# A change to a kernel

A Trainium2 kernel in raw Bass. Each change is traced through the code before it is run; then its result is given, and at the end why.

## The inputs

From the reference program:

~~~python
D_MODEL = 1024
BATCH = 1
SEQ = 512
DEPTH = 2
N_META = 16
NORM_EPS = 1e-6
SSM_D_INNER = 2 * D_MODEL
SSM_HEAD_DIM = 64
SSM_HEADS = SSM_D_INNER // SSM_HEAD_DIM
SSM_GROUPS = 4
SSM_HEADS_PER_GROUP = SSM_HEADS // SSM_GROUPS
SSM_STATE = 128
SSM_CONV = 4
SSM_CHUNK = 256
SSM_CONV_DIM = SSM_D_INNER + 2 * SSM_GROUPS * SSM_STATE
SSM_IN_DIM = SSM_D_INNER + SSM_CONV_DIM + SSM_HEADS
SB_HEAD_DIM = 64
SB_HEADS = D_MODEL // SB_HEAD_DIM
SB_WIDTH = SB_HEADS * SB_HEAD_DIM
SB_Q_BLOCK = 128
D_FF = 256 * ((8 * D_MODEL // 3 + 255) // 256)
FFN_CONV = 3
CHUNK = 64
LEFT_CHUNKS = 8
BAND = LEFT_CHUNKS + 1
ATTN_HEAD_DIM = 64
ATTN_HEADS = D_MODEL // ATTN_HEAD_DIM
MAX_REL = 256
DN_HEAD_DIM = 128
DN_HEADS = D_MODEL // DN_HEAD_DIM
DN_WIDTH = DN_HEADS * DN_HEAD_DIM
CONV_K = 4
D_FF_2 = 4 * D_MODEL
EPS = 1e-6
N_MIXERS = 2
N_ATTN_LAYERS = (DEPTH + 1) // 2
N_DN_LAYERS = DEPTH // 2
_drawn_inputs = setup_inputs
def setup_inputs(seed=0):
    out = dict(first_inputs(seed))
    for name, value in second_inputs(seed + 1).items():
        if name != "x":
            out[name + "_2"] = value
    return out
def setup_inputs(seed=0):
    import zlib
    import numpy as np
    out = dict(_drawn_inputs(seed))
    spreads = {}
    factors = {'kv_norm': 4.79,
     'sb_norm': 8.0,
     'ffn_norm': 2.884,
     'ffn_conv_b': 2.796,
     'attn_norm_2': 8.0,
     'attn_rel_bias_2': 4.111,
     'dn_norm_2': 3.619,
     'dn_head_norm_2': 6.276,
     'mlp_norm_2': 3.118,
     'final_norm_2': 2.872}
    for name, (base, spread) in spreads.items():
        noise = np.random.default_rng([zlib.crc32(name.encode()), seed]).standard_normal(out[name].shape)
        drawn = base * np.exp(spread * noise) if base else spread * noise
        out[name] = jnp.asarray(drawn.astype(out[name].dtype))
    for name, factor in factors.items():
        out[name] = (out[name] * factor).astype(out[name].dtype)
    return out
~~~

## The kernel

This version passes the check below. Parts that the changes do not touch are left out, as marked.

~~~python
from contextlib import ExitStack
import concourse.bass as bass
from concourse import mybir
F32 = mybir.dt.float32
F32R = mybir.dt.float32r
ACT = mybir.ActivationFunctionType
ALU = mybir.AluOpType
AX = mybir.AxisListType.X
P = 128
D = 1024
KT = D // P
META = 16
# ... lines 13 to 73 left out
def build_program(nc, slabs, params, x_in, rel_in, consts_in, out):
    ctx = ExitStack()
    with ctx:
        sems = {}
        def S(name):
            if name not in sems:
                sems[name] = ctx.enter_context(nc.semaphore(name))
            return sems[name]
# ... lines 82 to 129 left out
        ps = ctx.enter_context(nc.psum_tensor("ps", [P, 8, 512], F32))
# ... lines 131 to 141 left out
        def col(name, k=0, rows=slice(0, P)):
            return par[rows, PARAM_AT[name] + k:PARAM_AT[name] + k + 1]
# ... lines 144 to 157 left out
        def slab_hi(act, s, i=0):
            n = s + AHEAD
            act.wait_ge(S(f"w_loaded{n % RING}"), 16 * (n // RING + 1) + 16 * i)
            act.activation(w_high[:, n % RING, :], w_raw[:, n % RING, :], ACT.Copy).then_inc(S("w_hi"), 1)
        def slab_lo(dve, s, i=0):
            n = s + AHEAD
            dve.wait_ge(S("w_hi"), n + 1 + 4 * i)
            dve.tensor_tensor(w_low[:, n % RING, :], w_raw[:, n % RING, :],
                              w_high[:, n % RING, :].bitcast(F32), ALU.subtract).then_inc(S("w_lo"), 1)
# ... lines 167 to 216 left out
        def blocks_pe(pe, s, bank, hi, lo, b0, b1, k0, start, stop, T=LA):
# ... lines 218 to 267 left out
        def split_hi(act, n, xi, kt, gain, T, gk=0):
            sem, v = after_residual(n, kt)
            act.wait_ge(sem, v)
            act.activation(xh[:, kt, 0:T], hv(kt, T), ACT.Copy, scale=gain_col(gain, gk + kt))\
               .then_inc(S("x_hi"), 1)
        def split_lo(dve, xi, kt, gain, T, gk=0):
            dve.wait_ge(S("x_hi"), KT * xi + kt + 1)
            dve.scalar_tensor_tensor(xl[:, kt, 0:T], hv(kt, T), gain_col(gain, gk + kt),
                                     xh[:, kt, 0:T].bitcast(F32), ALU.mult, ALU.subtract).then_inc(S("x_lo"), 1)
# ... lines 277 to 309 left out
        def residual_act(act, name, T, n=None, split=None, join=False, first=0):
            s0, kgs = SLAB0[name], KGS[name]
            for u in range(KT):
# ... lines 313 to 322 left out
                elif n == 9:
# ... lines 324 to 329 left out
                    act.activation(hv(u, T), hv(u, T), ACT.Copy, scale=col("final_norm_2", u)).then_inc(S("y_gain"), 1)
# ... lines 331 to 375 left out
        def ffn_dve(dve, layer, n, split):
# ... lines 377 to 380 left out
            for r, k in enumerate(FFN_ROUNDS):
# ... lines 382 to 385 left out
                def hid_lo(q, i):
                    dve.wait_ge(S("mid_hi"), mid0 + q + 1 + 2 * i)
                    dve.tensor_tensor(tile_of(ml, q + 2 * i, TD), t1[:, q, 0:TD], tile_of(mh, q + 2 * i, TD).bitcast(F32),
                                      ALU.subtract).then_inc(S("mid_lo"), 1)
# ... lines 390 to 410 left out
        def ffn_act(act, layer, n, n_next, split):
# ... lines 412 to 415 left out
            for r, k in enumerate(FFN_ROUNDS):
# ... lines 417 to 421 left out
                def body(j, i):
# ... lines 423 to 429 left out
                    else:
                        act.wait_ge(S("hidden"), g0 + q + 1 + 2 * i)
                        act.activation(tile_of(mh, q + 2 * i, TD), t1[:, q, 0:TD], ACT.Copy).then_inc(S("mid_hi"), 1)
# ... lines 433 to 440 left out
        def mlp_dve(dve, layer, n, split):
            stats_dve(dve, n)
            for r in range(MT // KT):
                name = f"mlp{layer}_up{r}"
                mid0, u0 = MID0[f"mlp{layer}"] + KT * r, 32 * layer + KT * r
                def hid_lo(j, i):
                    dve.wait_ge(S("mid_hi"), mid0 + j + 1 + 4 * i)
                    dve.wait_ge(S("squared"), u0 + j + 1 + 4 * i)
                    dve.tensor_tensor(ml[:, bass.ds(j + 4 * i, 1), 0:SEQ].rearrange("p a t -> p (a t)"),
                                      t2[:, j % 2, 0:SEQ],
                                      mh[:, bass.ds(j + 4 * i, 1), 0:SEQ].rearrange("p a t -> p (a t)").bitcast(F32),
                                      ALU.subtract).then_inc(S("mid_lo"), 1)
# ... lines 453 to 524 left out
        def vtok_pe(pe, src, T, sem, base, first, bank=4):
# ... lines 526 to 535 left out
        def vtok_dve(dve, dst, T, first, bank=4):
# ... lines 537 to 603 left out
        def ssd_pe(pe):
# ... lines 605 to 640 left out
            def prep(g, k):
# ... lines 642 to 648 left out
                elif k == BT:
                    for c in range(3):
                        mm = pe.transpose(ps[:, b, P * c:P * c + P], bc_t[:, g, P * c:P * c + P], ident[:])
                elif k < U:
# ... lines 653 to 660 left out
            def y_pair(p):
# ... lines 662 to 667 left out
                both = [(64 * z, 64 * (e + z), 2 * p + z) for z in range(2)]
                for i in range(4):
                    for po, d, hh in both:
                        pe.matmul(ps[po:po + 64, Y_BANK, P * i:P * i + P], x_tok[:, g % 2, i, d:d + 64],
                                  dec[:, hh % 4, P * i:P * i + P], start=True, stop=True, skip_group_check=True)
                for po, d, hh in both:
                    pe.matmul(ps[po:po + 64, Y_BANK + 1, 0:META], x_tok[:, g % 2, 3, d:d + 64], ext[:, hh, :],
                              start=True, stop=False, skip_group_check=True)
                for po, d, hh in both:
# ... lines 677 to 756 left out
        def ssd_act(act):
# ... lines 758 to 788 left out
            def pick_pair(p):
                op = act.activation(pick2[:, p % 2, :].rearrange("p (a n) -> p a n", a=2),
                                    pick_r[:, 2 * p:2 * p + 2].rearrange("p (a o) -> p a o", o=1).to_broadcast((P, 2, 64)),
                                    ACT.Copy)
# ... lines 793 to 809 left out
            def group_hi(g, f):
                t = 4 * g + f
                act.wait_ge(S("hg_full"), t + 1)
                act.activation(hg_hi[:, t, :], X[:, t, :], ACT.Copy).then_inc(S("hg_hi"), 1)
            def take_prep(g, k):
# ... lines 815 to 818 left out
                elif k == BT:
                    dst, src = bc_t[:, g, 0:3 * P], ps[:, b, 0:3 * P]
                elif k < U:
# ... lines 822 to 825 left out
                act.activation(dst, src, ACT.Copy).then_inc(S("ssd_prep_taken"), 1)
# ... lines 827 to 834 left out
            for j in range(XT):
                if j:
                    slab_hi(act, Z0 + j)
                if j == 2:
# ... lines 839 to 841 left out
                    for rows, k in ((R32, 0), (R_LO, SSM_HEADS), (R_NONE, 0)):
                        act.activation(pick_r[rows, :], ident[rows, k:k + SSM_HEADS], ACT.Copy)
                    act.activation(sel_r[:], ident, ACT.Copy).then_inc(S("ssd_split"), 1)
                if j == 7:
                    act.wait_ge(S("ssd_scan"), 1)
                    act.activation(a_two[R2, :], a_rows[R2, :], ACT.Copy)
# ... lines 848 to 900 left out
        def ssd_dve(dve):
# ... lines 902 to 915 left out
            def decay_rows():
# ... lines 917 to 929 left out
                dve.tensor_scalar(later_r[:], causal, 1.0, BIG, ALU.subtract, ALU.mult).then_inc(S("ssd_split"), 1)
# ... lines 931 to 937 left out
            def source():
                dve.wait_ge(S("ssd_split"), 3)
                dve.tensor_tensor(source_rows, a_rows[R32, :], ln_rows, ALU.subtract)
                dve.tensor_tensor(a_two[R_LO, :], a_rows[R_LO, :], a_two[R_LO, :].bitcast(F32), ALU.subtract)\
                   .then_inc(S("ssd_split"), 1)
            def tokens():
# ... lines 944 to 950 left out
                dve.tensor_tensor(w_tok[:].rearrange("p c h -> p (c h)"), ps[:, 6, 160:256],
                                  a_tok[:, 0:3, :].rearrange("p c h -> p (c h)"), ALU.subtract)
                for t, n, i in ((ext, P, 3), (corner, META, 4)):
                    dve.tensor_tensor(t[0:n, :, :], ps[0:n, 5, :].rearrange("p (h t) -> p h t", h=SSM_HEADS),
                                      a_tok[0:n, i, :].rearrange("p (h o) -> p h o", o=1)
                                      .to_broadcast((n, SSM_HEADS, META)), ALU.subtract)
# ... lines 957 to 1006 left out
            def group_lo(g, f):
                t = 4 * g + f
                dve.wait_ge(S("hg_hi"), t + 1)
                dve.tensor_tensor(hg_lo[:, t, :], X[:, t, :], hg_hi[:, t, :].bitcast(F32),
                                  ALU.subtract).then_inc(S("hg_lo"), 1)
# ... lines 1012 to 1067 left out
            for w in range(SSM_HEADS - FIRST_OUT, 4 * KT):
# ... lines 1069 to 1074 left out
                elif w == 19:
# ... lines 1076 to 1079 left out
                elif w == 20:
                    group_lo(last, 2)
                    group_lo(last, 3)
                elif w > 3 * KT:
# ... lines 1084 to 1156 left out
        def sb_pe(pe):
            gemm(pe, "k", xh, xl, LA, ready=(S("x_lo"), 16), norm=2)
            def v_half(f, half, bank):
                s = SV + 2 * f
                if half == 0:
# ... lines 1162 to 1164 left out
                    elif f > 1:
# ... lines 1166 to 1287 left out
        def sb_act(act):
            stats_act(act, 2, LA)
            for j in range(KT):
# ... lines 1291 to 1295 left out
                act.activation(mh[:, j, :], h[:, j, :], ACT.Copy, scale=col("sb_norm", j)).then_inc(S("x_hi"), 1)
# ... lines 1297 to 1323 left out
            def softplus_hi(hh):
                if hh:
                    act.wait_ge(S("sb_sums"), 3 * hh)
                for k in range(3):
                    act.wait_ge(S("sb_masked"), 3 * hh + k + 1)
                    for high, o, e, part in SP_SPLIT:
                        if part == k:
                            op = act.activation(high, sp_t[:, hh % 2, o:e], ACT.Copy)
                    op.then_inc(S("sb_sp_hi"), 1)
            def out_hi(hh):
                po, b0 = 64 * (hh % 2), sb_base(hh)
                act.wait_ge(S("sb_values"), hh + 1)
                for bk, c, l0, m in O_PIECES:
                    op = act.activation(o_hi[po:po + 64, hh // 2, l0:l0 + m], ps[po:po + 64, b0 + bk, c:c + m], ACT.Copy)
                op.then_inc(S("sb_o_hi"), 1)
            act.activation(tri_r[:], neg_tri, ACT.Copy).then_inc(S("sb_tri"), 1)
# ... lines 1340 to 1354 left out
        def sb_dve(dve):
            stats_dve(dve, 2)
            for j in range(KT):
# ... lines 1358 to 1360 left out
                dve.scalar_tensor_tensor(ml[:, j, :], h[:, j, :], col("sb_norm", j), mh[:, j, :].bitcast(F32),
                                         ALU.mult, ALU.subtract).then_inc(S("x_lo"), 1)
# ... lines 1363 to 1392 left out
            def softplus_lo(hh):
                for k in range(3):
# ... lines 1395 to 1397 left out
                    for high, o, e, part in SP_SPLIT:
                        if part == k:
                            op = dve.tensor_tensor(sp_lo[:, hh % 2, o:e], sp_t[:, hh % 2, o:e], high.bitcast(F32), ALU.subtract)
                    op.then_inc(S("sb_sp_lo"), 1)
            def out_lo(hh):
                po, b0 = 64 * (hh % 2), sb_base(hh)
                dve.wait_ge(S("sb_o_hi"), hh + 1)
                for bk, c, l0, m in O_PIECES:
                    op = dve.tensor_tensor(o_lo[po:po + 64, hh // 2, l0:l0 + m], ps[po:po + 64, b0 + bk, c:c + m],
                                           o_hi[po:po + 64, hh // 2, l0:l0 + m].bitcast(F32), ALU.subtract)
# ... lines 1408 to 1430 left out
            for hh in range(NH):
# ... lines 1432 to 1442 left out
                elif hh % 2:
# ... lines 1444 to 1547 left out
        def rel_pe(pe):
# ... lines 1549 to 1632 left out
            for hh in range(NH):
                if hh + 1 < NH:
                    scores(hh + 1)
                for k in range(3):
# ... lines 1637 to 1643 left out
                    elif k == 1:
# ... lines 1645 to 1648 left out
                        elif hh % 2:
# ... lines 1650 to 1653 left out
        def rel_act(act):
# ... lines 1655 to 1664 left out
            def take_t(hh):
# ... lines 1666 to 1668 left out
                act.activation(probT[:, hh % 2, 0:512], ps[:, 3, :], ACT.Copy).then_inc(S("rel_ta"), 1)
            def out_hi(p):
                act.wait_ge(S("rel_values"), p + 1)
                act.activation(mh[:, p, 0:SEQ], ps[:, O_BANK, :], ACT.Copy).then_inc(S("rel_o_hi"), 1)
# ... lines 1673 to 1690 left out
        def rel_dve(dve):
            slab_lo(dve, SR)
            join_dve(dve)
            def take_unit(n):
# ... lines 1695 to 1699 left out
                elif kind == 1:
# ... lines 1701 to 1742 left out
            def out_lo(p):
                dve.wait_ge(S("rel_o_hi"), p + 1)
                dve.tensor_tensor(ml[:, p, 0:SEQ], ps[:, O_BANK, :], mh[:, p, 0:SEQ].bitcast(F32),
                                  ALU.subtract).then_inc(S("rel_o"), 1)
# ... lines 1747 to 1770 left out
            for hh in range(NH):
# ... lines 1772 to 1787 left out
                elif hh % 2:
# ... lines 1789 to 1806 left out
        CH = 4
        take = scratch("dn_", A0, A_SIZE)
        k_tok = take("k_tok", CH, D)
        big = [take(f"big{i}", CH, P) for i in range(8)]
        t1a = [sb(f"dn_t{i}", CH, P, at=at) for i, at in enumerate(
            [T1_AT, T1_AT + 2048, T2_AT, T2_AT + 2048, PAD_AT, PAD_AT + 2048, CACC_AT, CACC_AT + 2048])]
        take_c = scratch("dnc_", C0, C_SIZE)
        big += t1a + [take_c("c0", CH, P), take_c("c1", CH, P)]
# ... lines 1815 to 1818 left out
        gc_tok = take_b("gc_tok", CH, DH)
        be_tok = take_b("be_tok", CH, DH)
        nbe_tok = take_b("nbe_tok", CH, DH)
        glast = [take_b(f"glast{z}", CH) for z in range(2)]
        eglast = [take_b(f"eglast{z}", CH) for z in range(2)]
        kfac = [take_b(f"kfac{z}", CH) for z in range(2)]
        dneg = take_b("dneg", 1)
        KB, QG, BV, DM, LT, PM, XM, XTM, KD = range(9)
# ... lines 1827 to 1847 left out
        HALF_P = P // 2
        DN_TOP, DN_LOW = slice(0, HALF_P), slice(HALF_P, P)
        DN_PARTS = 2
        DN_CP = CH // DN_PARTS
        DN_STEP = 2 // DN_PARTS
        def dn_packed(t, q, rows=slice(0, P)):
            return t[rows, DN_CP * q:DN_CP * q + DN_CP, 0:HALF_P]
        def dn_packed_bank(bank, q, rows=slice(0, P)):
            return ps[rows, bank, HALF_P * DN_CP * q:HALF_P * DN_CP * (q + 1)].rearrange("p (a b) -> p a b", b=HALF_P)
        def dn_turn_bank(b0, q):
            return b0 + (2 if DN_PARTS == 1 else 2 * q)
        dn_ident = levels[:, 6, 0:HALF_P]
        def dn_over_chunks(m):
            return m.rearrange("p (o n) -> p o n", o=1).to_broadcast((P, CH, HALF_P))
        def dn_pe(pe):
# ... lines 1863 to 1869 left out
            def after_z(j):
# ... lines 1871 to 1880 left out
                    to_tokens(lambda f: v_tmp[:, f, :], j - 1, 1, 2)
                elif j == 5:
                    pe.wait_ge(S("vtok_taken"), 4)
                    pe.wait_ge(S("dn_scan"), CH)
                    pe.wait_ge(S("dn_softplus"), 5)
                    for c in range(CH):
                        pe.transpose(ps[:, 1, 8 * c:8 * c + 8], g_rows[R8, P * c:P * c + P], ident[R8, R8])
                    for c in range(CH):
                        mm = pe.transpose(ps[:, 3, 8 * c:8 * c + 8], ab_t[RB, P * c:P * c + P], ident[RB, RB])
                    mm.then_inc(S("dn_rows_t"), 1)
                elif j == 6:
                    pe.wait_ge(S("dn_tok"), 2)
                    pe.wait_ge(S("l2_done"), 8)
                    to_tokens(lambda f: X[:, 8 + f, :], 0, *K_BANKS[0])
                elif j == 7:
                    pe.wait_ge(S("l2_ln"), 16)
                    for i in (1, 3, 2):
                        if i == 3:
                            pe.wait_ge(S("k_tokens"), 1)
                        to_tokens(lambda f: X[:, 8 + f, :], i, *K_BANKS[i])
            gemm(pe, "dn_z", xh, xl, SEQ, between=after_z)
            pe.wait_ge(S("tile_taken"), tiles_out("dn_z"))
            pe.wait_ge(S("l2_done"), 16)
            pe.wait_ge(S("k_tokens"), 2)
            def out_sums(pr):
                for z in range(2):
                    pe.wait_ge(S("dn_osq"), 2 * pr + z + 1)
                    pe.wait_ge(S("dn_kb"), min(2 * pr + 2 + z + 1, DH))
                    pe.matmul(ps[:, 4 * z + 1, :], ones[:, 0:P], osq[z][:, 0:SEQ], start=True, stop=True)\
                      .then_inc(S("dn_osum"), 1)
            for pr in range(DH // 2):
                both = [(z, 2 * pr + z, 4 * z, buf[z]) for z in range(2)]
                for z, hh, b0, w in both:
                    if pr:
                        pe.wait_ge(S("dn_vnew"), 8 * (pr - 1) + 6 + z + 1)
                    elif z:
                        pe.wait_ge(S("vtok_taken"), 6)
                    pe.matmul(ps[:, b0, :], ident[R8, hh:hh + 1].to_broadcast((DH, P)), g_rows[R8, 0:SEQ],
                              start=True, stop=True)
                    pe.matmul(ps[:, b0 + 1, :], ident[RB, 32 + hh:33 + hh].to_broadcast((DH, P)), ab_t[RB, 0:SEQ],
                              start=True, stop=True).then_inc(S("dn_bc"), 1)
                for z, hh, b0, w in both:
                    pe.wait_ge(S("dn_kb"), hh + 1)
                    if pr:
                        pe.wait_ge(S("dn_oraw"), hh - 1)
                        pe.wait_ge(S("dn_state"), 6 * (pr - 1) + 4 + z + 1)
                    for c in range(CH):
                        pe.matmul(ps[:, b0 + 2, P * c:P * c + P], kc(hh, c), w[KB][:, c, :], start=True, stop=True)
                    for c in range(CH):
                        mm = pe.matmul(ps[:, b0 + 3, P * c:P * c + P], kc(hh, c), X[:, hh, P * c:P * c + P],
                                       start=True, stop=True)
                    mm.then_inc(S("dn_kk"), 1)
                def dn_turn(bank, c, a):
                    for r in (DN_TOP, DN_LOW):
                        mm = pe.matmul(ps[r, bank, HALF_P * c:HALF_P * c + HALF_P], a[r, c, 0:HALF_P], ident[r, r],
                                       start=True, stop=True, skip_group_check=True)
                    return mm
                def dn_block(bank, c, a, b):
                    for r in (DN_TOP, DN_LOW):
                        mm = pe.matmul(ps[r, bank, HALF_P * c:HALF_P * c + HALF_P], a[r, c, 0:HALF_P], b[r, c, 0:HALF_P],
                                       start=True, stop=True, skip_group_check=True)
                    return mm
                for z, hh, b0, w in both:
                    pe.wait_ge(S("dn_l0"), hh + 1)
                    for c in range(CH):
                        mm = dn_turn(b0 + 2, c, w[KB])
                    mm.then_inc(S("dn_pw"), 2)
                    if z == 0 and pr:
                        out_sums(pr - 1)
                for k in range(1, 6):
                    for z, hh, b0, w in both:
                        if k == 1:
                            pe.wait_ge(S("dn_glast"), hh + 1)
                        pe.wait_ge(S("dn_lk"), 10 * pr + 2 * (k - 1) + z + 1)
                        for q in range(DN_PARTS):
                            pe.wait_ge(S("dn_xm"), 24 * pr + 4 * (k - 1) + 2 * z + DN_STEP * (q + 1))
                            for c in range(DN_CP * q, DN_CP * q + DN_CP):
# ... lines 1958 to 1971 stand in the diff
                            pe.wait_ge(S("dn_xt"), 28 * pr + 4 * k + 2 * z + DN_STEP * (q + 1))
                            for c in range(DN_CP * q, DN_CP * q + DN_CP):
                                mm = dn_turn(dn_turn_bank(b0, q), c, w[XTM])
                            mm.then_inc(S("dn_pt"), DN_STEP)
                for z, hh, b0, w in both:
                    for q in range(DN_PARTS):
                        pe.wait_ge(S("dn_xm"), 24 * pr + 20 + 2 * z + DN_STEP * (q + 1))
                        for c in range(DN_CP * q, DN_CP * q + DN_CP):
                            mm = pe.matmul(ps[DN_LOW, b0 + 2 * q, HALF_P * c:HALF_P * c + HALF_P], w[LT][DN_TOP, c, HALF_P:P], w[XM][DN_TOP, c, 0:HALF_P],
                                           start=True, stop=True, skip_group_check=True)
                        mm.then_inc(S("dn_pw"), DN_STEP)
                for z, hh, b0, w in both:
# ... lines 1984 to 1990 stand in the diff
                    if c:
                        for z, hh, b0, w in both:
                            pe.wait_ge(S("dn_state"), 6 * pr + 2 * (c - 1) + z + 1)
                            pe.matmul(ps[:, b0, 0:P], kc(hh, c), state[z][:], start=True, stop=True).then_inc(S("dn_ks"), 1)
                        for z, hh, b0, w in both:
                            pe.matmul(ps[:, b0 + 2, P * c:P * c + P], state[z][:], w[QG][:, c, :], start=True, stop=False)
                    for z, hh, b0, w in both:
                        if c:
                            pe.wait_ge(S("dn_resid"), 6 * pr + 2 * (c - 1) + z + 1)
                        else:
                            pe.wait_ge(S("dn_xt"), 28 * pr + 24 + 2 * z + 2)
                            pe.wait_ge(S("dn_prep"), hh + 1)
                        src = resid[z] if c else w[BV][:, 0, :]
                        pe.matmul(ps[:, b0 + 1, 0:P], w[XTM][DN_TOP, c, :], src[DN_TOP, :], start=True, stop=False, skip_group_check=True)
                        pe.matmul(ps[DN_LOW, b0 + 1, 0:P], w[XTM][DN_LOW, c, 0:HALF_P], src[DN_LOW, :],
                                  start=False, stop=True, skip_group_check=True).then_inc(S("dn_vp"), 1)
                    for z, hh, b0, w in both if c < CH - 1 else ():
                        pe.wait_ge(S("dn_vnew"), 8 * pr + 2 * c + z + 1)
                        pe.matmul(ps[:, b0 + 3, 0:P], w[KD][:, c, :], vnew[z][:], start=True, stop=True).then_inc(S("dn_sp"), 1)
                    for z, hh, b0, w in both:
                        pe.wait_ge(S("dn_vnew"), 8 * pr + 2 * c + z + 1)
                        mm = pe.matmul(ps[:, b0 + 2, P * c:P * c + P], vnew[z][:], w[PM][:, c, :], start=c == 0, stop=True)
                        if c == CH - 1:
                            mm.then_inc(S("dn_sp"), 1)
            out_sums(DH // 2 - 1)
            pe.wait_ge(S("dn_oln"), DH)
            pe.wait_ge(S("dn_o"), 1)
            gemm(pe, "dn_out", mh, ml, SEQ, ready=(S("dn_o"), 0))
        def dn_act(act):
            stats_act(act, 7, SEQ)
            slabs_act(act, "ab")
            slab_hi(act, SLAB0["dn_qk"])
            conv_stage_act(act, "dn_qk", 24, None, CONV0["dn_in"], SEQ, lambda k: tile_of(X, k, SEQ))
            def values_body(j):
                slab_hi(act, SLAB0["dn_v"] + j + 1)
                if 1 <= j:
                    l2_square(act, j - 1)
                act.wait_ge(S("conv"), CONV0["dn_in"] + 64 + 4 * (j + 1))
                act.activation(v_tmp[:, j, 0:SEQ], cacc[:, j % 2, 0:SEQ], ACT.Silu).then_inc(S("conv_used"), 1)
            for j in range(KT):
                values_body(j)
            def l2_factors(g):
                for u in range(4 * g, 4 * g + 4):
                    act.wait_ge(S("l2_sum"), u + 1)
                    act.activation(l2_buf[u % NL2], ps[:, 4 + u % 4, :], ACT.Ln, bias=eps_col[:]).then_inc(S("l2_ln"), 1)
                for u in range(4 * g, 4 * g + 4):
                    act.wait_ge(S("l2_ln"), u + 1)
                    act.activation(l2_buf[u % NL2], l2_buf[u % NL2], ACT.Exp, scale=-0.5).then_inc(S("l2_r"), 1)
            sem = S("dn_softplus")
            for j in range(KT):
                if j:
                    slab_hi(act, SLAB0["dn_z"] + j)
                if j == 0:
                    act.preload_act_table_set("natural_log_exp_and_others")
                    softplus_act(act, sem, 0, ab_t[R8, 0:SEQ], col("dn_dt_bias_2", 0, R8), row_buf[0], row_buf[1])
                    act.activation(dneg[R8, :], col("dn_a_log_2", 0, R8), ACT.Exp).then_inc(sem, 1)
                    act.activation(ab_t[RB, 0:SEQ], ab_t[RB, 0:SEQ], ACT.Sigmoid).then_inc(sem, 1)
                elif j in (2, 3, 5, 6):
                    if j == 2:
                        act.preload_act_table_set("natural_log_exp_and_others")
                    l2_factors((2, 3, 5, 6).index(j))
            act.wait_ge(S("dn_tok"), 1)
            act.activation(nbe_tok[:].rearrange("p a b -> p (a b)"), gc_tok[:].rearrange("p a b -> p (a b)"),
                           ACT.Exp).then_inc(sem, 1)
            def z_gates():
                for j in range(KT):
                    act.wait_ge(S("tile_taken"), taken("dn_z", j, 0))
                    act.activation(zd_t[:, j, 0:SEQ], zd_t[:, j, 0:SEQ], ACT.Silu).then_inc(S("dn_z_silu"), 1)
                act.preload_act_table_set("natural_log_exp_and_others")
            act.wait_ge(S("slab_done"), SLAB0["dn_out"])
            for i, n in ((0, 5), (3, 7)):
                act.wait_ge(S("vtok_ready"), n)
                act.activation(k_tok[:, i, 0:SEQ], ps[:, K_BANKS[i][0], :], ACT.Copy)
                act.activation(k_tok[:, i, SEQ:2 * SEQ], ps[:, K_BANKS[i][0] + K_BANKS[i][1], :], ACT.Copy)\
                   .then_inc(S("k_tokens"), 1)
            def out_squares(pr):
                for z in range(2):
                    act.wait_ge(S("dn_sp"), 8 * pr + 6 + z + 1)
                    act.activation(osq[z][:, 0:SEQ], ps[:, 4 * z + 2, :], ACT.Square).then_inc(S("dn_osq"), 1)
            def out_factors(pr):
                for z in range(2):
                    act.wait_ge(S("dn_osum"), 2 * pr + z + 1)
                    act.activation(osq[z][:, 0:SEQ], ps[:, 4 * z + 1, :], ACT.Ln, scale=1.0 / P,
                                   bias=eps_col[:]).then_inc(S("dn_oln"), 1)
                for z in range(2):
                    act.wait_ge(S("dn_oln"), 2 * pr + z + 1)
                    act.activation(osq[z][:, 0:SEQ], osq[z][:, 0:SEQ], ACT.Exp, scale=-0.5).then_inc(S("dn_ors"), 1)
            def out_hi(pr):
                for z in range(2):
                    hh = 2 * pr + z
                    act.wait_ge(S("dn_ofull"), 2 * hh + 2)
                    act.activation(mh[:, hh, 0:SEQ], zd_t[:, hh, 0:SEQ], ACT.Copy).then_inc(S("dn_o_hi"), 1)
            for pr in range(DH // 2):
                both = [(z, 2 * pr + z, 4 * z, buf[z]) for z in range(2)]
                for z, hh, b0, w in both:
                    act.wait_ge(S("dn_bc"), hh + 1)
                    for c in range(CH):
                        op = act.activation(w[DM][:, c, :], ps[:, b0, P * c:P * c + P], ACT.Relu, scale=-1.0,
                                            bias=gc_tok[:, c, hh:hh + 1])
                    op.then_inc(S("dn_dm"), 1)
                    act.wait_ge(S("dn_dm"), hh + 1)
                    act.activation(w[DM][:], w[DM][:], ACT.Exp, scale=-1.0).then_inc(S("dn_edm"), 1)
                for z, hh, b0, w in both:
                    act.activation(w[QG][:].rearrange("p a b -> p (a b)"), ps[:, b0, :], ACT.Exp).then_inc(S("dn_egc"), 1)
                    act.activation(glast[z][:], ps[:, b0, P - 1:SEQ:P], ACT.Copy).then_inc(S("dn_glast"), 1)
                    act.wait_ge(S("dn_glast"), hh + 1)
                    for c in range(CH):
                        act.activation(kfac[z][:, c:c + 1], gc_tok[:, c, hh:hh + 1], ACT.Exp, scale=-1.0,
                                       bias=glast[z][:, c:c + 1])
                    if pr:
                        act.wait_ge(S("dn_state"), 6 * (pr - 1) + 4 + z + 1)
                    act.activation(eglast[z][:], glast[z][:], ACT.Exp).then_inc(S("dn_kf"), 1)
                if pr:
# ... lines 2104 to 2115 stand in the diff
                        for c in range(CH):
                            op = act.activation(buf[z][BV][:, c, :], B[:, c, P * (2 * pr + z):P * (2 * pr + z) + P], ACT.Copy,
                                                scale=be_tok[:, c, 2 * pr + z:2 * pr + z + 1])
                        op.then_inc(S("dn_bv"), 1)
                    elif k in (4, 5):
                        if k == 5 and pr:
                            out_hi(pr - 1)
                        act.wait_ge(S("k_tokens"), 2)
                        act.wait_ge(S("vtok_taken"), 6)
                        for c in range(CH):
                            op = act.activation(buf[z][KD][:, c, :], k_tok[:, c, P * (2 * pr + z):P * (2 * pr + z) + P], ACT.Copy,
                                                scale=kfac[z][:, c:c + 1])
                        op.then_inc(S("dn_prep"), 1)
                if pr == 0:
                    z_gates()
                out_squares(pr)
            out_factors(DH // 2 - 1)
            out_hi(DH // 2 - 1)
            residual_act(act, "dn_out", SEQ, 8, (8, "mlp_norm_2", KT))
        def dn_dve(dve):
            stats_dve(dve, 7)
            dve.wait_ge(S("levels_loaded"), 16)
            dve.tensor_copy(levels[DN_LOW, 0:6, DN_TOP], levels[DN_LOW, 0:6, DN_LOW]).then_inc(S("levels_loaded"), 1)
            for r in (DN_TOP, DN_LOW):
                dve.tensor_copy(dn_ident[r, :], ident[r, r]).then_inc(S("levels_loaded"), 1)
            dve.memset(pad[:, :, 0:3], 0.0)
            slab_lo(dve, SLAB0["ab"])
            dve.wait_ge(S("stat_ready"), 7)
            dve.wait_ge(S("sumsq"), 7 * 7)
            take_scaled(dve, "ab", 0, 0, ab_t[:, 0:SEQ], SEQ)
            conv_stage_dve(dve, "dn_qk", 24, "dn_conv_w_2", CONV0["dn_in"], SEQ)
            conv_stage_dve(dve, "dn_v", 40, "dn_conv_w_2", CONV0["dn_in"] + 64, SEQ)
            sem = S("dn_rows")
            def decay_rows():
                softplus_dve(dve, sem, 0, S("dn_softplus"), 3, ab_t[R8, 0:SEQ], col("dn_dt_bias_2", 0, R8), *row_buf)
                dve.wait_ge(S("dn_softplus"), 4)
                dve.tensor_scalar(dneg[R8, :], dneg[R8, :], -1.0, None, ALU.mult).then_inc(sem, 1)
                dve.wait_ge(sem, 10)
                dve.tensor_scalar(row_buf[3], row_buf[4], dneg[R8, :], None, ALU.mult).then_inc(sem, 1)
                dve.wait_ge(sem, 11)
                for c in range(CH):
                    dve.tensor_tensor_scan(g_rows[R8, P * c:P * c + P], ones[R8, 0:P], row_buf[3][:, P * c:P * c + P], 0.0,
                                           ALU.mult, ALU.add).then_inc(S("dn_scan"), 1)
            def l2_apply(g):
                for u in range(4 * g, 4 * g + 4):
                    t = l2_tile(u)
                    dve.wait_ge(S("l2_r"), u + 1)
                    dve.scalar_tensor_tensor(X[:, t, 0:SEQ], X[:, t, 0:SEQ], P ** -0.5 if t < 8 else 1.0,
                                             l2_buf[u % NL2], ALU.mult, ALU.mult).then_inc(S("l2_done"), 1)
            def take_tokens(dst, i, n, bank, step):
                dve.wait_ge(S("vtok_ready"), n + 1)
                dve.tensor_copy(dst[:, i, 0:SEQ], ps[:, bank, :])
                dve.tensor_copy(dst[:, i, SEQ:2 * SEQ], ps[:, bank + step, :]).then_inc(S("vtok_taken"), 1)
            lows_begin(dve, "dn_z")
            for j in range(KT):
                take_scaled(dve, "dn_z", j, 0, zd_t[:, j, 0:SEQ], SEQ)
                if j == 7:
                    dve.wait_ge(S("slab_done"), SLAB0["dn_out"])
                    take_tokens(k_tok, 1, 5, *K_BANKS[1])
                    take_tokens(k_tok, 2, 7, *K_BANKS[2])
                slab_lo(dve, SLAB0["dn_z"] + j)
                if 1 <= j <= 4:
                    take_tokens(B, j - 1, j - 1, 1, 2)
                if j == 1:
                    decay_rows()
                if j == 5:
                    dve.wait_ge(S("dn_rows_t"), 1)
                    dve.tensor_copy(gc_tok[:].rearrange("p a b -> p (a b)"), ps[:, 1, 0:32]).then_inc(S("dn_tok"), 1)
                    dve.tensor_copy(be_tok[:].rearrange("p a b -> p (a b)"), ps[:, 3, 0:32]).then_inc(S("dn_tok"), 1)
                if j in (3, 4):
                    l2_apply(j - 3)
                elif j == 6:
                    l2_apply(2)
                    l2_apply(3)
            dve.wait_ge(S("dn_softplus"), 6)
            dve.wait_ge(S("dn_tok"), 2)
            dve.scalar_tensor_tensor(nbe_tok[:].rearrange("p a b -> p (a b)"), nbe_tok[:].rearrange("p a b -> p (a b)"),
                                     -1.0, be_tok[:].rearrange("p a b -> p (a b)"), ALU.mult, ALU.mult)\
               .then_inc(S("dn_nbe"), 1)
            dve.wait_ge(S("dn_nbe"), 1)
            def norm_out(hh):
                o, g = v_tmp[:, hh, 0:SEQ], zd_t[:, hh, 0:SEQ]
                dve.wait_ge(S("dn_ors"), hh + 1)
                dve.wait_ge(S("dn_oraw"), hh + 1)
                dve.scalar_tensor_tensor(o, o, col("dn_head_norm_2"), osq[hh % 2][:, 0:SEQ],
                                         ALU.mult, ALU.mult).then_inc(S("dn_ofull"), 1)
                dve.wait_ge(S("dn_ofull"), 2 * hh + 1)
                if hh == 0:
                    dve.wait_ge(S("dn_z_silu"), 8)
                dve.tensor_tensor(g, o, g, ALU.mult).then_inc(S("dn_ofull"), 1)
            def out_lo(pr):
                for z in range(2):
                    hh = 2 * pr + z
                    dve.wait_ge(S("dn_o_hi"), hh + 1)
                    dve.tensor_tensor(ml[:, hh, 0:SEQ], zd_t[:, hh, 0:SEQ], mh[:, hh, 0:SEQ].bitcast(F32),
                                      ALU.subtract).then_inc(S("dn_o"), 1)
            for pr in range(DH // 2):
                both = [(z, 2 * pr + z, 4 * z, buf[z]) for z in range(2)]
                for z, hh, b0, w in both:
                    dve.wait_ge(S("dn_bc"), hh + 1)
                    dve.tensor_tensor(w[KB][:].rearrange("p a b -> p (a b)"), X[:, 8 + hh, 0:SEQ], ps[:, b0 + 1, :],
                                      ALU.mult).then_inc(S("dn_kb"), 1)
                def first_update(z, hh, b0, w):
                    dve.wait_ge(S("dn_l0"), hh + 1)
                    dve.tensor_tensor(w[XTM][:, :, DN_TOP], dn_over_chunks(dn_ident), w[KB][:, :, DN_TOP], ALU.subtract)\
                       .then_inc(S("dn_xt"), 2)
                def untransposed(z, hh, b0, w):
                    dve.wait_ge(S("dn_pw"), 28 * pr + 2 * z + 2)
                    dve.tensor_tensor(w[XM][:, :, DN_TOP], dn_over_chunks(dn_ident),
                                      ps[:, b0 + 2, 0:HALF_P * CH].rearrange("p (a b) -> p a b", b=HALF_P), ALU.subtract)\
                       .then_inc(S("dn_xm"), 2)
                for z, hh, b0, w in both:
                    dve.wait_ge(S("dn_kk"), hh + 1)
                    dve.wait_ge(S("dn_mask"), hh + 1)
                    kk = ps[:, b0 + 2, :].rearrange("p (a b) -> p a b", a=CH)
                    dve.tensor_tensor(w[LT][DN_TOP, :, :], kk[DN_TOP, :, :], w[DM][DN_TOP, :, :], ALU.mult).then_inc(S("dn_lt"), 1)
                    dve.tensor_tensor(w[LT][DN_LOW, :, DN_TOP], kk[DN_LOW, :, DN_LOW], w[DM][DN_LOW, :, DN_LOW], ALU.mult).then_inc(S("dn_lt"), 1)
                    if z:
                        untransposed(*both[0])
                    dve.wait_ge(S("dn_lt"), 2 * hh + 2)
                    dve.tensor_tensor(w[KB][:, :, DN_TOP], w[LT][:, :, DN_TOP], dn_over_chunks(levels[:, 0, DN_TOP]), ALU.mult)\
# ... lines 2237 to 2245 stand in the diff
                    dve.tensor_tensor(q, q, X[:, hh, 0:SEQ], ALU.mult)
# ... lines 2247 to 2256 stand in the diff
                            op.then_inc(S("dn_xt"), DN_STEP)
                    for z, hh, b0, w in both if k < 6 else ():
                        for q in range(DN_PARTS):
# ... lines 2260 to 2265 stand in the diff
                        norm_out(2 * pr - 5 + k)
                    elif k == 5 and pr:
                        out_lo(pr - 1)
                for c in range(CH):
                    if c:
                        for z, hh, b0, w in both:
                            dve.wait_ge(S("dn_ks"), 6 * pr + 2 * (c - 1) + z + 1)
                            dve.scalar_tensor_tensor(resid[z][:], ps[:, b0, 0:P], nbe_tok[:, c, hh:hh + 1], w[BV][:, c, :],
                                                     ALU.mult, ALU.add).then_inc(S("dn_resid"), 1)
                    for z, hh, b0, w in both:
                        dve.wait_ge(S("dn_vp"), 8 * pr + 2 * c + z + 1)
                        dve.tensor_copy(vnew[z][:], ps[:, b0 + 1, 0:P]).then_inc(S("dn_vnew"), 1)
                    for z, hh, b0, w in both if c < CH - 1 else ():
                        dve.wait_ge(S("dn_sp"), 8 * pr + 2 * c + z + 1)
                        if c:
                            dve.wait_ge(S("dn_state"), 6 * pr + 2 * (c - 1) + z + 1)
                            op = dve.scalar_tensor_tensor(state[z][:], state[z][:], eglast[z][:, c:c + 1], ps[:, b0 + 3, 0:P],
                                                          ALU.mult, ALU.add)
                        else:
                            op = dve.tensor_copy(state[z][:], ps[:, b0 + 3, 0:P])
                        op.then_inc(S("dn_state"), 1)
                for z, hh, b0, w in both:
                    dve.wait_ge(S("dn_osq"), hh + 1)
                    dve.tensor_copy(v_tmp[:, hh, 0:SEQ], ps[:, b0 + 2, :]).then_inc(S("dn_oraw"), 1)
            norm_out(DH - 2)
            norm_out(DH - 1)
            out_lo(DH // 2 - 1)
            residual_dve(dve, "dn_out", SEQ, (8, "mlp_norm_2", KT))
        def dn_pool(pool):
            lows_pool(pool, "dn_qk")
            lows_begin(pool, "dn_v")
            for j in range(2):
                slab_lo(pool, SLAB0["dn_v"] + j)
            for j in range(2, KT):
                slab_lo(pool, SLAB0["dn_v"] + j)
            pool.wait_ge(S("l2_sq"), N_EARLY)
            pool.wait_ge(S("conv_used"), 2 + 48)
            for u in range(N_EARLY, 16):
                if u >= NL2:
                    pool.wait_ge(S("l2_done"), u - NL2 + 1)
                pool.tensor_tensor(l2_buf[u % NL2], X[:, l2_tile(u), 0:SEQ], X[:, l2_tile(u), 0:SEQ], ALU.mult)\
                    .then_inc(S("l2_sq"), 1)
            pool.wait_ge(S("levels_loaded"), 19)
            for pr in range(DH // 2):
                both = [(z, 2 * pr + z, 4 * z, buf[z]) for z in range(2)]
                for z, hh, b0, w in both:
                    pool.wait_ge(S("dn_edm"), hh + 1)
                    pool.affine_select(out=w[DM][:], in_=w[DM][:], compare_op=ALU.is_ge, fill=0.0, base=0,
                                       pattern=[[0, CH], [1, P]], channel_multiplier=-1).then_inc(S("dn_mask"), 1)
                for k in range(1, 6):
                    for z, hh, b0, w in both:
                        pool.wait_ge(S("dn_pw"), 28 * pr + 4 * (k - 1) + 2 * z + 2)
                        if k == 1:
                            pool.wait_ge(S("dn_xt"), 28 * pr + 2 * z + 2)
                        pool.tensor_tensor(w[KB][:, :, DN_TOP], w[LT][:, :, DN_TOP], dn_over_chunks(levels[:, k, DN_TOP]), ALU.mult)\
                            .then_inc(S("dn_lk"), 1)
            stats_pool(pool, 8, SEQ)
        def ffn_parts(layer, n, xi, n_next, split):
            def pool(e):
                lows_pool(e, f"ffn{layer}_up0")
                stats_pool(e, n_next, SEQ if layer else LA)
            def tensor(e):
                ffn_pe(e, layer, n, xi)
            return (tensor, lambda e: ffn_dve(e, layer, n, split), lambda e: ffn_act(e, layer, n, n_next, split), pool)
        def mlp_parts(layer, n, xi, n_next, split):
            def pool(e):
                stats_pool(e, n_next, SEQ)
            def tensor(e):
                mlp_pe(e, layer, n, xi)
                if n_next == 9:
                    stats_pe(e, n_next, SEQ)
            return (tensor, lambda e: mlp_dve(e, layer, n, split), lambda e: mlp_act(e, layer, n, n_next, split), pool)
        Y_ON_POOL = (5, 6, 7)
        def finish(eng, tiles, sem):
            eng.wait_ge(S("rstd_ready"), stat_no(9) + 1)
            eng.wait_ge(S("y_gain"), KT)
# ... lines 2342 to 2347 left out
        nothing = lambda e: None
# ... lines 2349 to 2536 left out
~~~

## The check

Each version is built for the chip and then run in the instruction-level simulator with its race detector on. The run must end, and the outputs must be finite and agree with the reference within bounds. A version can fail by a data race, a semaphore race, a deadlock, NaN or inf, wrong values, a read of memory that it has not written, or a refusal by the build. The simulator fills memory that was never written with NaN and refuses most reads of bytes that still belong to an earlier tile.

## Change 1, to the kernel above

~~~diff
--- before.py
+++ after.py
@@ -1958,14 +1958,14 @@
                                 mm = dn_block(b0 + 2 * q, c, w[KB], w[XM])
                             mm.then_inc(S("dn_pw"), DN_STEP)
                     for z, hh, b0, w in both:
-                        if k == 1:
-                            if pr:
-                                pe.wait_ge(S("dn_oln"), 2 * pr - 2 + z + 1)
+                        if k == 1 and pr:
+                            pe.wait_ge(S("dn_oln"), 2 * pr - 2 + z + 1)
+                        if k == 2:
                             pe.wait_ge(S("dn_pm"), hh + 1)
                         for q in range(DN_PARTS):
                             pe.wait_ge(S("dn_w"), 24 * pr + 4 * (k - 1) + 2 * z + DN_STEP * (q + 1))
                             for c in range(DN_CP * q, DN_CP * q + DN_CP):
-                                mm = dn_block(b0 + 1 + 2 * q, c, w[DM], w[XTM])
+                                mm = dn_block(b0 + 1 + (2 * q if k > 1 else 0), c, w[KB][:, :, DN_LOW], w[XTM])
                             mm.then_inc(S("dn_px"), DN_STEP)
                     for z, hh, b0, w in both:
                         for q in range(DN_PARTS):
@@ -1984,7 +1984,7 @@
                     for q in range(DN_PARTS):
                         pe.wait_ge(S("dn_w"), 24 * pr + 20 + 2 * z + DN_STEP * (q + 1))
                         for c in range(DN_CP * q, DN_CP * q + DN_CP):
-                            mm = pe.matmul(ps[DN_TOP, b0 + 1 + 2 * q, HALF_P * c:HALF_P * c + HALF_P], w[DM][DN_LOW, c, 0:HALF_P], w[XTM][DN_LOW, c, 0:HALF_P],
+                            mm = pe.matmul(ps[DN_TOP, b0 + 1 + 2 * q, HALF_P * c:HALF_P * c + HALF_P], w[KB][DN_LOW, c, HALF_P:P], w[XTM][DN_LOW, c, 0:HALF_P],
                                            start=True, stop=True, skip_group_check=True)
                         mm.then_inc(S("dn_px"), DN_STEP)
                 for c in range(CH):
@@ -2104,12 +2104,10 @@
                     out_factors(pr - 1)
                 for k in range(1, 7):
                     for z, hh, b0, w in both:
-                        if k == 1:
-                            act.wait_ge(S("dn_pm"), hh + 1)
                         rows = DN_LOW if k == 6 else slice(0, P)
                         for q in range(DN_PARTS):
                             act.wait_ge(S("dn_pw"), 28 * pr + 4 * k + 2 * z + DN_STEP * (q + 1))
-                            act.activation(dn_packed(w[DM], q, rows), dn_packed_bank(b0 + 2 * q, q, rows), ACT.Copy)\
+                            act.activation(w[KB][rows, DN_CP * q:DN_CP * q + DN_CP, DN_LOW], dn_packed_bank(b0 + 2 * q, q, rows), ACT.Copy)\
                                .then_inc(S("dn_w"), DN_STEP)
                     z = k % 2
                     if k in (2, 3):
@@ -2237,9 +2235,6 @@
                        .then_inc(S("dn_l0"), 1)
                     first_update(z, hh, b0, w)
                 untransposed(*both[1])
-                for z, hh, b0, w in both:
-                    dve.tensor_tensor(w[PM][:], ps[:, b0 + 3, :].rearrange("p (a b) -> p a b", a=CH), w[DM][:],
-                                      ALU.mult).then_inc(S("dn_pm"), 1)
                 def queries(z, hh, b0, w):
                     dve.wait_ge(S("dn_egc"), hh + 1)
                     q = w[QG][:].rearrange("p a b -> p (a b)")
@@ -2247,10 +2242,10 @@
                 for k in range(1, 7):
                     for z, hh, b0, w in both:
                         for q in range(DN_PARTS):
-                            dve.wait_ge(S("dn_px"), 24 * pr + 4 * (k - 1) + 2 * z + DN_STEP * (q + 1))
+                            dve.wait_ge(S("dn_px"), 24 * pr + 4 * (k - 1) + 2 * z + (DN_STEP * (q + 1) if k > 1 else 2))
                             if k < 6:
                                 v = dn_packed(w[XTM], q)
-                                op = dve.tensor_tensor(v, v, dn_packed_bank(b0 + 1 + 2 * q, q), ALU.subtract)
+                                op = dve.tensor_tensor(v, v, dn_packed_bank(b0 + 1 + (2 * q if k > 1 else 0), q), ALU.subtract)
                             else:
                                 op = dve.tensor_scalar(w[XTM][DN_TOP, DN_CP * q:DN_CP * q + DN_CP, DN_LOW], dn_packed_bank(b0 + 1 + 2 * q, q, DN_TOP),
                                                        -1.0, None, ALU.mult)
@@ -2260,6 +2255,10 @@
                             dve.wait_ge(S("dn_pt"), 20 * pr + 4 * (k - 1) + 2 * z + DN_STEP * (q + 1))
                             dve.tensor_copy(dn_packed(w[XM], q), dn_packed_bank(dn_turn_bank(b0, q), q)).then_inc(S("dn_xm"), DN_STEP)
                     if k == 1:
+                        for z, hh, b0, w in both:
+                            dve.tensor_tensor(w[PM][:], ps[:, b0 + 3, :].rearrange("p (a b) -> p a b", a=CH), w[DM][:],
+                                              ALU.mult).then_inc(S("dn_pm"), 1)
+                    elif k == 2:
                         queries(*both[0])
                         queries(*both[1])
                     elif k in (3, 4) and pr:
~~~

### Trace

1. The hunks in order.
 - `dn_pe`, k loop: the `dn_pm` wait goes from k == 1 to k == 2. The `dn_px` block takes its left operand from `w[KB][:, :, DN_LOW]` instead of `w[DM]`, and at k == 1 both q write bank `b0+1`.
 - `dn_pe`, last product: the left operand becomes `w[KB][DN_LOW, c, HALF_P:P]`.
 - `dn_act`: the `dn_pm` wait is gone, and the copy lands in KB columns 64:128.
 - `dn_dve`: the PM multiply leaves its place before the k loop.
 - `dn_dve`, k loop: at k == 1 the wait is the full 2 and the read is from bank `b0+1`.
 - `dn_dve`: PM now follows the k == 1 trip, and `queries` moves to k == 2.

2. Shapes and operands. `DN_PARTS` is 2, so `DN_CP` = 2 and `DN_STEP` = 1. The ACT destination is `[rows, 2q:2q+2, 64:128]`, which is 2 chunks of 64, equal to the bank view 128q:128q+128. `dn_block` indexes the slice again as `a[r, c, 0:HALF_P]`, giving KB columns 64:128 of chunk c. Each matmul contracts 64 rows from partition 0 or 64, with both operands on the same rows. For k = 6, ACT writes rows 64:128 and the last product reads the same rows and columns. All are SBUF inputs and a PSUM output, so they are legal.

3. Are KB columns 64:128 free when W arrives? The full tile is written under `dn_kb` and read whole by `kc(hh, c), w[KB][:, c, :]`. After that the printed readers are `dn_turn` and `dn_block` with `0:HALF_P` and `first_update` with `DN_TOP`; the mask multiplies write KB with `DN_TOP`. ACT's first write, pr = 0, z = 0, q = 0, waits for `dn_pw` 5. PE produces that after the `dn_kk` products, and the Trainium skill's TensorE page says matmuls start and complete in program order. The high columns are dead by then.

4. Does Pool collide with ACT or PE in KB? For k = 2 Pool waits for `dn_pw` 28pr+4+2z+2 and writes `w[KB][:, :, DN_TOP]`, while ACT may write W for k = 1 and PE may read it. Pool's bytes are columns 0:64 of each chunk; the others use 64:128 of each chunk. The address ranges interleave, but no byte is shared. Pool against PE's read of the low columns is held by the same `dn_pw` wait as before.

5. Can ACT overwrite W before PE has read it? W for step k waits for `dn_pw` 28pr+4k+2z+q+1. PE issues that product after `dn_px` of step k-1 for both z, and matmuls complete in order. At k = 6 the `dn_pw` product comes after the `dn_px` of k = 5 likewise. The next pair's DVE write of KB waits for `dn_bc`, which PE issues after its last W read and after its `dn_w` waits. Closed on both sides.

6. Is the old data in DM still right for the later PM? DM is made by Relu, Exp and `affine_select`, and DVE waits for `dn_mask` before the `LT` products. W no longer goes there, so nothing printed writes DM until the next pair's Relu. That Relu waits for `dn_bc`, and PE passes `dn_pm` at k == 2 before issuing it. So the read of DM for PM precedes the rewrite through `dn_pm` and `dn_bc`.

7. Is bank `b0+3` held until PM? Its QK product is written under `dn_kk`. At k = 1 pw goes to `b0` and `b0+2`, px to `b0+1` only, and the turn to `b0` and `b0+2`. At k = 2 pw again uses `b0` and `b0+2`; px with q = 1 goes to `b0+3` after `pe.wait_ge(S("dn_pm"), hh + 1)`. `out_sums` uses 4z+1. The bank keeps its contents, and no engine meets DVE there.

8. Bank `b0+1` at k = 1. Could PE write its q = 1 half while DVE reads the q = 0 half? That would be a collision by the Trainium skill's PSUM page. DVE waits for 24pr+2z+2 for both q: for pr = 0, z = 0 the value 2, z = 1 the value 4. Both halves are complete, so the question closes. The halves are columns 0:128 and 128:256, and DVE reads the matching ones. Each product has `start=True, stop=True`; the later start clears bits and not data, so the first half survives.

9. Who else has used `b0+1`? For pr = 0 the beta broadcast is read by KB, and PE waited for `dn_kb`. For pr > 0 `out_sums(pr - 1)` writes 4z+1 and ACT reads it with Ln; `dn_oln` 2pr-2+z+1 is still waited for at k == 1. The next writer, k = 2 px, needs `dn_w` of k = 2, which follows `dn_pw`, `dn_xm`, `dn_pt` and finally `dn_xt` of both halves. DVE's read is finished by then.

10. Counts. `dn_px` and `dn_w` get 4 per k over six k: 24 per pair. `dn_xt` gets 4 from `first_update` and 24 from the loop: 28. `dn_xm` keeps 4 + 20 = 24. `dn_pm` stays one per head in head order. The last pair's `dn_px` waits run to 24·4 = 96, which PE reaches. One engine increments each of these, in the order of the waits.

11. Can the later PM make a cycle? DVE at k = 1 does xt for both z (needs px), then xm for both z (needs `dn_pt`), then PM. PE at k = 1 needs `dn_w`, `dn_xt` and `dn_xm`, none after PM. PE's k = 2 px needs `dn_pm`, while DVE's PM needs nothing from k = 2. ACT's k = 1 copies need only `dn_pw`. No cycle.

12. The moved `queries`. It waits for `dn_egc`, set before ACT's k loop, and multiplies QG in place. PE first reads QG at c = 1, after `dn_state`, which DVE emits long after k == 2. The `elif` chain still reaches 3, 4 and 5. PM's PE reader comes after `dn_pm` too; the earlier pair's PM reads precede this pair's `dn_kk`.

13. Did the removed ACT wait guard anything else? ACT's BV, KD and `kfac` writes keep `dn_pw` in front of them, and PE passed the previous pair's `dn_resid`, `dn_vnew` and `dn_state` before it. The definition of `buf` is left out; `big` holds 8 + 8 + 2 = 18 tiles, exactly nine for each z, so separate KB and DM tiles fit the printed lines.

14. Weighing. No fault was met. The riskiest access is the shared bank `b0+1` at k = 1, and the DVE wait for 2 closes it; next is PM's late read of `b0+3`, closed by the `dn_pm` wait at k == 2. The forecast is that the version passes, with the omitted `buf` lines as the residual doubt.

Verdict before the run: it passes the check (chance of passing: 91 in 100).

### Result

The version passed the check.

## Why change 1 passed

A near version failed with a data race:

~~~text
PsumBankConflict: PSUM bank conflict (core 0): DVE READ(ps) and the earlier PE WRITE(ps) both use PSUM bank 1, partitions 0-31, and nothing orders them: the earlier instruction is PE instruction #14622 and engine DVE is only synchronized with PE instructions through #14619.
Prior Instruction I-23409 :  PE Matmult out=[dt.float32@ps_set+704:[[4096, 64], [1, 64]]] in=[dt.float32@dn_big7_126_set+384:[[512, 64], [1, 64]], dt.float32@dn_big0_119_set+448:[[512, 64], [1, 64]]] start_tensor_calc=True stop_tensor_calc=True tile_size=(64, 64) tile_position=(0, 0) 
[cut]
~~~

From that version to this one:

~~~diff
--- before.py
+++ after.py
@@ -2243,5 +2243,5 @@
                     for z, hh, b0, w in both:
                         for q in range(DN_PARTS):
-                            dve.wait_ge(S("dn_px"), 24 * pr + 4 * (k - 1) + 2 * z + DN_STEP * (q + 1))
+                            dve.wait_ge(S("dn_px"), 24 * pr + 4 * (k - 1) + 2 * z + (DN_STEP * (q + 1) if k > 1 else 2))
                             if k < 6:
                                 v = dn_packed(w[XTM], q)
~~~

The weakest place is the first trip. At k == 1 both halves of `dn_px` for a head land in bank `b0+1`: `b0 + 1 + (2 * q if k > 1 else 0)`. `b0+3` still holds the product that PM reads only after that trip. With a wait for the q = 0 half alone, DVE reads the q = 0 columns of a bank into which PE may still be writing q = 1.

The passing line waits `2` at k == 1 for either q, so both halves are complete before the first read. The near version waited `DN_STEP * (q + 1)`, which is 1 for pr = 0, z = 0, q = 0.

Its message fits that trip. `ps_set+704` is 512 + 192: bank 1, chunk 3. `dn_big0` at 448 is 384 + 64, chunk 3 of KB's high columns, and `dn_big7` at 384 is chunk 3 of XTM. DVE is ordered through #14619, and #14622 is the third matmul after it: chunk 2 top, chunk 2 low, chunk 3 top. That makes #14619 likely the last q = 0 product.

The deciding rule is in the message and in the Trainium skill's PSUM page: two engines may not use one bank and quadrant unordered, even at disjoint columns. `b0+3` is kept until PM by `dn_pm` at k == 2.

On a chip. No chip run of this version is shown, and a pass in the simulator leaves that open.

The trace in hindsight. The forecast was right. Step 8 decided it, naming the shared bank and the full wait of 2 that the near version lacks; steps 7 and 9 close `b0+3` and the next writer of `b0+1`.

Step 13 is false in part: "BV, KD and `kfac` writes keep `dn_pw` in front of them". The `kfac` writes stand before ACT's k loop, after `dn_bc` and `dn_glast`, so neither the removed wait nor that pair's `dn_pw` precedes them. ACT itself is their only printed reader. Step 13 also leaned on the left-out `buf` lines; the message's `dn_big0` and `dn_big7` fit KB = 0 and XTM = 7 for z = 0. The pass settles that doubt for the simulator.

To carry over. When a change moves two partial results in the same quadrants from separate PSUM banks into one bank, check that the reader of the first part waits for the last write into that bank, or that the second write waits for that read, even though the columns are disjoint.
